# A change to a kernel

A Trainium2 kernel in Tile for eight cores. Each change is traced through the code before it is run; then its result is given, and at the end why.

## The inputs

From the reference program:

~~~python
D_MODEL = 1024
BATCH = 1
SEQ = 256
DEPTH = 4
N_MIXERS = 3
N_A = (DEPTH + 2) // 3
N_B = (DEPTH + 1) // 3
N_C = DEPTH // 3
BLOCK = 128
N_META = 16
PAD = BLOCK - N_META
NEG = -1e30
DEEPNORM_ALPHA = (2.0 * DEPTH) ** 0.25
DEEPNORM_BETA = (8.0 * DEPTH) ** -0.25
LN_EPS = 1e-5
RMS_EPS = 1e-6
FOX_HEADS = 16
FOX_HEAD_DIM = 64
FOX_GATE_BIAS = 4.0
SWA_Q_HEADS = 16
SWA_KV_HEADS = 2
SWA_HEAD_DIM = 64
WINDOW = 128
ROPE_THETA = 500000.0
ROPE_DIM = SWA_HEAD_DIM // 4
MLA_HEADS = 16
MLA_Q_LORA = 384
MLA_KV_LORA = 256
MLA_NOPE = 64
MLA_ROPE = 32
MLA_V = 64
MLA_ROPE_THETA = 10000.0
D_FF = 2816
CONV_W = 3
kernel_name = "hybrid_fox_swa_mla_convffn_trunk"
~~~

The reference program's inputs, by name, type and shape, before any split over the cores:

~~~text
x: bfloat16 [1, 256, 1024]
meta_tokens: bfloat16 [16, 1024]
ln1_g: bfloat16 [4, 1024]
ln1_b: bfloat16 [4, 1024]
ln2_g: bfloat16 [4, 1024]
ln2_b: bfloat16 [4, 1024]
fox_w_in: bfloat16 [2, 1024, 3088]
fox_b_f: bfloat16 [2, 16]
fox_w_o: bfloat16 [2, 1024, 1024]
swa_w_in: bfloat16 [1, 1024, 1280]
swa_sinks: bfloat16 [1, 16]
swa_w_o: bfloat16 [1, 1024, 1024]
mla_w_a: bfloat16 [1, 1024, 672]
mla_g_q: bfloat16 [1, 384]
mla_g_kv: bfloat16 [1, 256]
mla_w_uq: bfloat16 [1, 384, 1536]
mla_w_ukv: bfloat16 [1, 256, 2048]
mla_w_o: bfloat16 [1, 1024, 1024]
ffn_w_in: bfloat16 [4, 1024, 5632]
ffn_conv_w: bfloat16 [4, 3, 5632]
ffn_conv_b: bfloat16 [4, 5632]
ffn_w_out: bfloat16 [4, 2816, 1024]
~~~

## The kernel

This version passes the check below. Lines that stand in the diff are not repeated here, as marked.

~~~python
import math
import numpy as np
import ml_dtypes
from concourse import mybir
import concourse.bass as bass
G = [list(range(8))]
bf = mybir.dt.bfloat16
hf = mybir.dt.float16
f32 = mybir.dt.float32
AF = mybir.ActivationFunctionType
OP = mybir.AluOpType
AX = mybir.AxisListType
CH = [(0, 144), (144, 128)]
ALPHA = 8.0 ** 0.25
BIG = 1e30
FW = [128, 128, 96]
def input_shard_spec():
    ax = ("core_a", "core_b", "hbm")
    return {
        "x": (None, None, ax),
        "meta_tokens": (None, ax),
        "ln1_g": (None, ax), "ln1_b": (None, ax), "ln2_g": (None, ax), "ln2_b": (None, ax),
        "fox_b_f": (None, ax),
        "fox_w_o": (None, None, ax),
        "swa_sinks": (None, ax),
        "swa_w_o": (None, None, ax),
        "mla_w_uq": (None, None, ax),
        "mla_w_ukv": (None, None, ax),
        "mla_w_o": (None, None, ax),
        "ffn_w_out": (None, None, ax),
    }
def _consts():
    b = ml_dtypes.bfloat16
    i = np.arange(128)
    causal = np.where(i[None, :] <= i[:, None], 0.0, BIG)
    q2 = np.zeros((128, 144))
    for h in (0, 32):
        for r in range(16):
            q2[h + r] = np.where(np.arange(144) <= 128 + r, 0.0, BIG)
    sw = np.full((128, 272), BIG)
    for r in range(128):
        q = 144 + r
        k = np.arange(272)
        sw[r] = np.where((k <= q) & ((k < 16) | (q - k < 128)), 0.0, BIG)
    s0 = np.zeros((128, 128)); s0[[0, 32, 64]] = 1
    s1 = np.zeros((128, 128)); s1[[1, 33, 65]] = 1
    sq = np.zeros((128, 128)); sq[[0, 32, 64], 0:16] = 1; sq[[1, 33, 65], 32:48] = 1
    rs = np.zeros((128, 128))
    for h in (0, 64):
        for m in range(16):
            rs[h + (m + 8) % 16, h + m] = 1
    rm = np.zeros((128, 128))
    kd = np.zeros((128, 128)); kr = np.zeros((128, 128))
    for h in (0, 32):
        for m in range(32):
            rm[h + (m + 16) % 32, h + m] = 1
            kd[96 + m, h + m] = 1
            kr[96 + (m + 16) % 32, h + m] = 1
    eye = np.eye(128)
    cb = np.concatenate([eye, causal, s0, s1, sq, rs, rm, kd, kr, q2, sw], axis=1).astype(b)
    t = np.arange(272, dtype=np.float32)
    def tab(dim, theta):
        inv = np.float32(theta) ** (-np.arange(0, dim, 2, dtype=np.float32) / dim)
        ang = t[:, None] * inv[None, :].astype(np.float32)
        return np.cos(ang).astype(np.float32).T, np.sin(ang).astype(np.float32).T
    c, s = tab(16, 500000.0)
    C1 = np.ones((128, 272), np.float32); S1 = np.zeros((128, 272), np.float32)
    for h in (0, 64):
        C1[h:h + 8] = c; C1[h + 8:h + 16] = c
        S1[h:h + 8] = -s; S1[h + 8:h + 16] = s
    c, s = tab(32, 10000.0)
    C2 = np.ones((128, 272), np.float32); S2 = np.zeros((128, 272), np.float32)
    for h in (0, 32):
        C2[h:h + 16] = c; C2[h + 16:h + 32] = c
        S2[h:h + 16] = -s; S2[h + 16:h + 32] = s
    cf = np.stack([C1, S1, C2, S2], axis=1).astype(np.float32)
    return np.ascontiguousarray(cb), np.ascontiguousarray(cf)
def kernel(tc, ins, outs):
    nc = tc.nc
    V, C, P, PE, SP = nc.vector, nc.scalar, nc.gpsimd, nc.tensor, nc.sync
    pid = nc.partition_id()
    cbn, cfn = _consts()
    cb_d = nc.inline_tensor(cbn, name="cb_tab")
    cf_d = nc.inline_tensor(cfn, name="cf_tab")
    from contextlib import ExitStack
    with ExitStack() as es:
        pool = es.enter_context(tc.sbuf_pool(name="const", bufs=1))
        wk = es.enter_context(tc.sbuf_pool(name="work", bufs=1))
        wk2 = es.enter_context(tc.sbuf_pool(name="work2", bufs=2))
        pu = es.enter_context(tc.psum_pool(name="pu", bufs=3))
        psS = es.enter_context(tc.psum_pool(name="pss", bufs=2))
        pst = es.enter_context(tc.psum_pool(name="pst", bufs=1))
        psy = es.enter_context(tc.psum_pool(name="psy", bufs=2))
# ... lines 94 to 99 stand in the diff
            if key != tag:
# ... lines 101 to 115 stand in the diff
        xs = sb([128, 2, 128], bf, "xs")
# ... lines 117 to 125 stand in the diff
        sel0, sel1, selq = cb[:, 256:384], cb[:, 384:512], cb[:, 512:640]
        rot_s, rot_m, kdup, krot = cb[:, 640:768], cb[:, 768:896], cb[:, 896:1024], cb[:, 1024:1152]
# ... lines 128 to 133 stand in the diff
        cin = sb([16, 2, 352], bf, "cin")
        for s in range(2):
            C.dma_start(out=cin[0:12, s, :], in_=ins["ffn_conv_w"].rearrange("l j n -> (l j) n")[:, bass.ds(pid * 352 + s * 2816, 352)])
            C.dma_start(out=cin[12:16, s, :], in_=ins["ffn_conv_b"][:, bass.ds(pid * 352 + s * 2816, 352)])
        gin = sb([5, 128], bf, "gin")
        C.dma_start(out=gin[0:3, :], in_=ins["mla_g_q"][0].rearrange("(k p) -> k p", p=128))
        C.dma_start(out=gin[3:5, :], in_=ins["mla_g_kv"][0].rearrange("(k p) -> k p", p=128))
        bfi = sb([2, 2], bf, "bfi")
        C.dma_start(out=bfi[:], in_=ins["fox_b_f"].rearrange("j h -> h j"))
        ski = sb([2, 1], bf, "ski")
        C.dma_start(out=ski[:], in_=ins["swa_sinks"].rearrange("j h -> h j"))
        W = {}
        loads = []
        def kview(ap):
            return ap.rearrange("(k p) n -> p k n", p=128)
        def add_load(out, in_):
# ... lines 150 to 180 stand in the diff
            W["swa_q"], W["swa_k"], W["swa_v"] = q, k, v
            add_load(q[:], w[:, :, bass.ds(pid * 128, 128)])
            kv = nc.s_assert_within((pid >> 2) * 64, min_val=0, max_val=64)
            add_load(k[:, :, 0:64], w[:, :, bass.ds(kv + 1024, 64)])
            add_load(k[:, :, 64:128], w[:, :, bass.ds(kv + 1024, 64)])
            add_load(v[:], w[:, :, bass.ds(kv + 1152, 64)])
        def mla_w():
            t = sb([128, 8, 128], bf, "mla_a"); W["mla_a"] = t
            hi = pid >> 2
            lo = pid & 3
            off = nc.s_assert_within(pid * 128 - hi * lo * 128 + hi * (lo > 0) * 32, min_val=0, max_val=544)
# ... lines 192 to 198 stand in the diff
            w = kview(ins["mla_w_ukv"][0])
            t = sb([128, 2, 2, 128], bf, "mla_ukv"); W["mla_ukv"] = t
            for h in range(2):
                for s in range(2):
                    add_load(t[:, :, s, h * 64:h * 64 + 64], w[:, :, h * 128 + s * 64:h * 128 + s * 64 + 64])
# ... lines 204 to 212 stand in the diff
        def emit_loads(n, after=None):
            for _ in range(n):
                if lpos[0] >= len(loads):
                    return
                o, i = loads[lpos[0]]
                lpos[0] += 1
# ... lines 219 to 225 stand in the diff
        nc.gpsimd.memset(ones1[:], 1.0)
        onesf = sb([128, 128], f32, "onesf")
        nc.gpsimd.memset(onesf[:], 1.0)
        eps_ln = sb([128, 1], f32, "eps_ln")
        nc.gpsimd.memset(eps_ln[:], 1e-5)
        eps_rms = sb([128, 1], f32, "eps_rms")
        nc.gpsimd.memset(eps_rms[:], 1e-6)
        hown = [sb([128, T], f32, f"hown{c}") for c, (t0, T) in enumerate(CH)]
        pt = PT()
        PE.transpose(pt[:, 0:16], xm[:, :], ident[0:16, 0:16])
        PE.transpose(pt[:, 16:144], xs[:, 0, :], ident)
        PE.transpose(pt[:, 144:272], xs[:, 1, :], ident)
        H = [None, None]
        def ag(c, pairs, pattern="R p f -> S p R f", stream=None):
            st = stream or f"s{c}"
            with tc.collective(replica_groups=G, shared_outs=[o for o, _ in pairs], sems=len(pairs), stream=st) as cc:
                incs = [cc.remote_dma_broadcast_einops(o, i, remote_sem=s, repeat=pattern)
                        for (o, i), s in zip(pairs, cc.sems)]
                trig = cc.last_trigger
                for (o, i), s, n in zip(pairs, cc.sems, incs):
                    cc.wait_inc(s, n, acquire=[o])
            return trig
        def new_H(c, hb):
            T = CH[c][1]
            H[c] = tw([128, 8, T], hf, "H", c)
# ... lines 251 to 259 stand in the diff
        for s in range(2):
            for i in range(3):
                PE.transpose(pt[0:FW[i], 16 + (s * 3 + i) * 16:32 + (s * 3 + i) * 16], cin[:, s, i * 128:i * 128 + FW[i]], ident[0:16, 0:16])
        PE.transpose(pt[:, 112:117], gin[:, :], ident[0:5, 0:5])
        V.tensor_copy(lnc[:], pt[:, 0:16])
        cwc = sb([128, 2, 3, 16], f32, "cwc")
        ncb = sb([128, 3, 4], f32, "ncb")
        gcol = sb([128, 5], f32, "gcol")
        for i in range(3):
            for s in range(2):
                V.tensor_copy(cwc[0:FW[i], s, i, :], pt[0:FW[i], 16 + (s * 3 + i) * 16:32 + (s * 3 + i) * 16])
            V.tensor_scalar(out=ncb[0:FW[i], i, :], in0=cwc[0:FW[i], 0, i, 12:16], scalar1=-1.0, scalar2=None, op0=OP.mult)
        V.tensor_copy(gcol[:], pt[:, 112:117])
        bff = sb([2, 2], f32, "bff")
        V.tensor_copy(bff[:], bfi[:])
        sink = sb([128, 1], bf, "sink")
        nc.gpsimd.memset(sink[:], 0.0)
        V.tensor_scalar(out=sink[0:2, :], in0=ski[:], scalar1=-1.0, scalar2=None, op0=OP.mult)
        qp = [[sb([128, 128], hf, f"qp{c}{h}") for h in range(2)] for c in range(2)]
        qz = sb([128, 128], hf, "qz")
# ... lines 280 to 303 stand in the diff
            for k in range(n):
                mm(ps[:, 0:T], wfn(k), rfn(k), k == 0, k == n - 1)
        def split_q(c, dst, dz, rows, wr):
            for h in range(2):
                r = rows[h]
                wr(dst[c][h][r, 0:128], r, slice(0, 128), h)
                if c == 0:
                    wr(dz[r, h * 32:h * 32 + 16], r, slice(128, 144), h)
        R64 = [slice(0, 64), slice(64, 128)]
        R32 = [slice(0, 32), slice(32, 64)]
        def evac_v(s, c, lhs, nk, wv, nw):
            tiles = [(0, slice(0, 128)), (1, slice(128, 144))] if c == 0 else [(2, slice(0, 128))]
            for kt, sl in tiles:
                n = sl.stop - sl.start
                ps = PU()
                for k in range(nk):
                    mm(ps[0:n, 0:nw], lhs(k, sl), wv(k), k == 0, k == nk - 1)
                C.copy(out=vp[s][0][kt][0:n, 0:64], in_=ps[0:n, 0:64])
                V.tensor_copy(vp[s][1][kt][0:n, 64:128], ps[0:n, nw - 64:nw])
        def softmax_tail(c, S, ncol, Pt, extra):
            mn = tw([128, 1], f32, "mn", c)
            V.tensor_reduce(out=mn[:], in_=S[:, 0:ncol + extra], axis=AX.X, op=OP.min)
            den = tw([128, 1], f32, "den", c)
# ... lines 327 to 333 stand in the diff
            nq = len(qparts)
            osb = tw([128, T], hf, "osb", c)
            o = PY()
            def scores(S, off, qsel, bsel, chunks, mask):
                first = True
                base = off
                for cc in chunks:
                    Tc = CH[cc][1] if mask != "q1" else 128
                    for i in range(nq):
                        mm(S[:, base:base + Tc], qsel(i), kparts[cc][i][:, 0:Tc], first, False)
                        first = False
                    if bias:
                        mm(S[:, base:base + Tc], bsel, crow[cc][:, 0:Tc], False, False)
                    base += Tc
                if swa:
                    mm(S[:, base:base + 1], bsel, sink[:], False, False)
                if mask == "q1":
                    mm(S[:, off:off + 128], ident, causal, False, True)
                elif mask == "q2":
                    mm(S[:, off:off + 144], ident, maskq2, False, True)
                elif swa:
                    mm(S[:, off:off + 272], ident, masksw, False, True)
                else:
                    mm(S[:, off + 144:off + 272], ident, causal, False, True)
            if c == 0:
                Pm = [tw([128, 130], hf, f"pA{h}", c) for h in range(2)]
                for h in range(2):
                    S = PS()
                    scores(S, 0, lambda i: qparts[i][0][c][h][:], SEL[h], [0], "q1")
# ... lines 363 to 369 stand in the diff
                for h in range(2):
                    PE.transpose(pt[:, h * 128:h * 128 + 128], Pm[h][:, 0:128], identh)
                PE.transpose(pt[:, 256:384], pz[:, 0:128], identh)
                PE.transpose(pt[:, 384:512], pz[:, 128:256], identh)
                pT = tw([128, 4, 128], hf, "pTA", c)
                V.tensor_copy(pT[:, 0:2, :], pt[:, 0:256].rearrange("p (a b) -> p a b", a=2))
                C.copy(out=pT[:, 2:4, :], in_=pt[:, 256:512].rearrange("p (a b) -> p a b", a=2))
                for h in range(2):
                    mm(o[:, 0:128], vp[vs][h][0][:], pT[:, h, :], h == 0, h == 1)
                n = 0
                for h in range(2):
                    for k in range(2):
                        mm(o[:, 128:144], vp[vs][h][k][:], pT[:, 2 + k, h * 32:h * 32 + 16], n == 0, n == 3)
                        n += 1
            else:
                n = 0
                for h in range(2):
# ... lines 387 to 393 stand in the diff
                    PE.transpose(pt[:, 256:384], Pb[:, 144:272], identh)
                    pT = tw([128, 3, 128], hf, f"pTB{h}", c)
                    (V.tensor_copy if h else C.copy)(pT[:], pt[:, 0:384].rearrange("p (a b) -> p a b", a=3))
                    for k in range(3):
                        mm(o[:, 0:128], vp[vs][h][k][:], pT[:, k, :], n == 0, n == 5)
                        n += 1
            V.tensor_copy(osb[:], o[:, 0:T])
            return osb
        def ln_and_gather(c, y_ps, gi, last=False):
            T = CH[c][1]
            y = tw([128, T], f32, "y", c)
# ... lines 405 to 418 stand in the diff
            C.activation(out=m2[:], in_=p2[:, 0:T], func=AF.Square)
            yc = tw([128, T], f32, "yc", c)
            V.tensor_tensor(out=yc[:], in0=y[:], in1=p2[:, 0:T], op=OP.subtract)
# ... lines 422 to 445 stand in the diff
        def fox(c, l, j):
# ... lines 447 to 453 stand in the diff
            C.activation(out=ax[:], in_=ax[:], func=AF.Exp, scale=-1.0)
            C.activation(out=ax[:], in_=ax[:], func=AF.Ln, bias=1.0)
            V.tensor_scalar(out=xg[:], in0=xg[:], scalar1=0.0, scalar2=None, op0=OP.min)
            cr = crf[c]
            V.tensor_tensor_scan(out=cr[:], data0=xg[:], data1=ax[:], initial=(0.0 if c == 0 else crf[0][:, 143:144]), op0=OP.add, op1=OP.subtract)
            V.tensor_copy(crow[c][0:2, :], cr[:])
            r1 = tw([2, T], f32, "r1", c)
            V.tensor_tensor(out=r1[:], in0=cr[:], in1=crow[c][0:2, :], op=OP.subtract)
            md = tw([2, T], bf, "md", c)
            V.tensor_copy(md[:], r1[:])
            V.tensor_copy(crow[c][32:34, :], md[:])
# ... lines 465 to 476 stand in the diff
            t0, T = CH[c]
            h = H[c]
            kT = KT[l % 2]
            qb = tw([128, 2, T], hf, "qb", c)
            q = PU()
            proj(q, lambda k: W["swa_q"][:, k, :], lambda k: h[:, k, :], 8, T)
            V.tensor_scalar(out=qb[:, 0, :], in0=q[:, 0:T], scalar1=-0.125, scalar2=None, op0=OP.mult)
            kp = PU()
            proj(kp, lambda k: W["swa_k"][:, k, :], lambda k: h[:, k, :], 8, T)
            C.copy(out=qb[:, 1, :], in_=kp[:, 0:T])
            r = PU()
            mm(r[:, 0:2 * T], rot_s, qb[:].rearrange("p a t -> p (a t)"), True, True)
            u = tw([128, 2, T], f32, "ru", c); w = tw([128, 2, T], f32, "rw", c)
            for i in range(2):
                V.tensor_tensor(out=u[:, i, :], in0=r[:, i * T:i * T + T], in1=cf[:, 1, t0:t0 + T], op=OP.mult)
                P.tensor_tensor(out=w[:, i, :], in0=qb[:, i, :], in1=cf[:, 0, t0:t0 + T], op=OP.mult)
            V.tensor_tensor(out=kT[c][:], in0=u[:, 1, :], in1=w[:, 1, :], op=OP.add)
            split_q(c, qp, qz, R64, lambda o, rr, s, hh: V.tensor_tensor(out=o, in0=u[rr, 0, s], in1=w[rr, 0, s], op=OP.add))
            evac_v(l % 2, c, lambda k, sl: h[:, k, sl], 8, lambda k: W["swa_v"][:, k, :], 64)
            osb = attention(c, l % 2, [[kT[0]], [kT[1]]], [(qp, qz)], False, True)
            out_proj(c, l, osb)
        def mla(c, l):
            t0, T = CH[c]
            h = H[c]
            kT = KT[l % 2]
            sc = -(96.0 ** -0.5)
            a = PU()
            proj(a, lambda k: W["mla_a"][:, k, :], lambda k: h[:, k, :], 8, T)
# ... lines 505 to 512 stand in the diff
            rs = PU()
            for k in range(3):
                mm(rs[:, 0:T], ones1[:], sq[:, k, :], k == 0, k == 2)
            for k in range(2):
                mm(rs[:, T:2 * T], ones1[:], sq[:, 3 + k, :], k == 0, k == 1)
            rr = tw([128, 2, T], f32, "rr", c)
            C.activation(out=rr[:, 0, :], in_=rs[:, 0:T], func=AF.Ln, scale=1.0 / 384, bias=eps_rms[:])
            C.activation(out=rr[:, 1, :], in_=rs[:, T:2 * T], func=AF.Ln, scale=1.0 / 256, bias=eps_rms[:])
            C.activation(out=rr[:], in_=rr[:], func=AF.Exp, scale=-0.5)
            ln = tw([128, 5, T], hf, "ln", c)
            for k in range(5):
                V.scalar_tensor_tensor(out=ln[:, k, :], in0=lat[:, k, :], scalar=gcol[:, k:k + 1], in1=rr[:, 0 if k < 3 else 1, :], op0=OP.mult, op1=OP.mult)
            kd = PU()
            mm(kd[:, 0:T], kdup, lat[:, 5, :], True, True)
            mm(kd[:, T:2 * T], krot, lat[:, 5, :], True, True)
            ku = tw([128, 2, T], f32, "ku", c)
            V.tensor_tensor(out=ku[:, 0, :], in0=kd[:, 0:T], in1=cf[:, 2, t0:t0 + T], op=OP.mult)
            V.tensor_tensor(out=ku[:, 1, :], in0=kd[:, T:2 * T], in1=cf[:, 3, t0:t0 + T], op=OP.mult)
            V.tensor_tensor(out=KR[c][:], in0=ku[:, 0, :], in1=ku[:, 1, :], op=OP.add)
            kp = PU()
            proj(kp, lambda k: W["mla_ukv"][:, k, 0, :], lambda k: ln[:, 3 + k, :], 2, T)
            C.copy(out=kT[c][:], in_=kp[:, 0:T])
            qrp = PU()
            proj(qrp, lambda k: W["mla_uq"][:, k, 1, :], lambda k: ln[:, k, :], 3, T)
            qb = tw([128, T], hf, "mqb", c)
            V.tensor_scalar(out=qb[:], in0=qrp[:, 0:T], scalar1=sc, scalar2=None, op0=OP.mult)
            q = PU()
            proj(q, lambda k: W["mla_uq"][:, k, 0, :], lambda k: ln[:, k, :], 3, T)
            split_q(c, qp, qz, R64, lambda o, r, s, hh: V.tensor_scalar(out=o, in0=q[r, s], scalar1=sc, scalar2=None, op0=OP.mult))
            r = PU()
            mm(r[:, 0:T], rot_m, qb[:], True, True)
            u = tw([128, T], f32, "mu", c); w = tw([128, T], f32, "mw", c)
            V.tensor_tensor(out=u[:], in0=r[:, 0:T], in1=cf[:, 3, t0:t0 + T], op=OP.mult)
            V.tensor_tensor(out=w[:], in0=qb[:], in1=cf[:, 2, t0:t0 + T], op=OP.mult)
            split_q(c, qr, qrz, R32, lambda o, rr_, s, hh: V.tensor_tensor(out=o, in0=u[rr_, s], in1=w[rr_, s], op=OP.add))
            evac_v(l % 2, c, lambda k, sl: ln[:, 3 + k, sl], 2, lambda k: W["mla_ukv"][:, k, 1, :], 128)
            osb = attention(c, l % 2, [[kT[0], KR[0]], [kT[1], KR[1]]], [(qp, qz), (qr, qrz)], False, False)
            out_proj(c, l, osb)
        def ffn(c, l, last=False):
            T = CH[c][1]
# ... lines 553 to 596 stand in the diff
                if l in (0, 3):
                    fox(c, l, l // 3)
                elif l == 1:
                    swa(c, l)
                else:
                    mla(c, l)
            for c in range(2):
                fin[c] = ffn(c, l, l == 3)
        for c in range(2):
            pt = PT()
            off = 16 if c == 0 else 0
            PE.transpose(pt[:, 0:128], fin[c][:, off:off + 128], ident)
            ob = tw([128, 128], bf, "ob", c)
            V.tensor_copy(ob[:], pt[:, 0:128])
            of = tw([128, 8, 128], bf, "of", c)
            ag(c, [(of[:], ob[:, :])])
            SP.dma_start(out=outs[0][0, c * 128:c * 128 + 128, :].rearrange("p (a b) -> p a b", a=8), in_=of[:])
~~~

## The check

Each version is built for the chip and then run in the instruction-level simulator with its race detector on. The run must end, and the outputs must be finite and agree with the reference within bounds. A version can fail by a data race, a semaphore race, a deadlock, NaN or inf, wrong values, a read of memory that it has not written, or a refusal by the build. The simulator fills memory that was never written with NaN and refuses most reads of bytes that still belong to an earlier tile. Tile gives a tile its slot at its first write; tiles of one tag take their slots in the order in which the code first writes them, while other ready work may be reordered; a deadlock over slots is found when the kernel is built.

## Change 1, to the kernel above

~~~diff
--- before.py
+++ after.py
@@ -94,6 +94,7 @@
         def sb(shape, dt, name):
             return pool.tile(shape, dt, name=name)
         SHARE = {"lat": "aT0", "sq": "aT1", "ln": "aT2"}
+        ALIAS = {"ku": "ru", "rr": "rw", "mu": "fe0", "mw": "fe1"}
         def tw(shape, dt, tag, c):
             p = wk2 if tag in ("H", "hb", "srow", "yy", "mn", "den", "rec") else wk
             key = SHARE.get(tag, tag)
@@ -101,15 +102,23 @@
                 n = {"aT0": 8, "aT1": 8, "aT2": 8, "oT": 8}[key]
                 full = p.tile([128, n, CH[c][1]], dt, name=f"{tag}_{c}", tag=f"{key}_{c}")
                 return full[0:shape[0], 0:shape[1], 0:shape[2]]
+            tag = ALIAS.get(tag, tag)
             return p.tile(shape, dt, name=f"{tag}_{c}", tag=f"{tag}_{c}")
         def PU():
             return pu.tile([128, 512], f32, name="pu_t", tag="pu")
         def PS():
             return psS.tile([128, 512], f32, name="ps_t", tag="ps")
+        bank = pst.tile([128, 512], f32, name="bank")
+        bank_b = bank[:].bitcast(bf)
+        bank_h = bank[:].bitcast(hf)
+        dmy = bank[:, 256:512]
         def PT():
-            return pst.tile([128, 1024], bf, name="pt_t", tag="pt")
+            return bank_b
         def PTH():
-            return pst.tile([128, 1024], hf, name="pt_h", tag="pt")
+            return bank_h
+        def warm(src, n=4):
+            for _ in range(n):
+                PE.matmul(dmy[:, 0:src.shape[-1]], identh[:], src, start=True, stop=True)
         def PY():
             return psy.tile([128, 512], f32, name="py_t", tag="py")
         C.preload_act_table_set("natural_log_exp_and_others")
@@ -117,9 +126,10 @@
         xm = sb([16, 128], bf, "xm")
         SP.dma_start(out=xs[:], in_=ins["x"][0].rearrange("(a p) d -> p a d", p=128))
         SP.dma_start(out=xm[:], in_=ins["meta_tokens"][:, :])
+        eye = sb([128, 128], bf, "eye")
+        C.dma_start(out=eye[:], in_=cb_d[:, 0:128])
+        ident = eye[:, :]
         cb = sb([128, cbn.shape[1]], bf, "cb")
-        C.dma_start(out=cb[:], in_=cb_d[:, :])
-        ident = cb[:, 0:128]
         identh = sb([128, 128], hf, "identh")
         V.tensor_copy(identh[:], ident)
         causal = cb[:, 128:256]
@@ -128,6 +138,7 @@
         maskq2 = cb[:, 1152:1296]
         masksw = cb[:, 1296:1568]
         SEL = [sel0, sel1]
+        load_cb = lambda: C.dma_start(out=cb[:, 128:], in_=cb_d[:, 128:])
         lin = sb([16, 128], bf, "lin")
         for n, nm in enumerate(["ln1_g", "ln1_b", "ln2_g", "ln2_b"]):
             C.dma_start(out=lin[4 * n:4 * n + 4, :], in_=ins[nm][:, :])
@@ -150,31 +161,31 @@
             loads.append((out, in_))
         def fox_w(j):
             w = kview(ins["fox_w_in"][j])
+            if j == 0:
+                for nm in "fqkv":
+                    W["fox_" + nm] = sb([128, 8, 128], bf, "fox_" + nm)
+                nc.vector.memset(W["fox_f"][:], 0.0)
+            add_load(W["fox_f"][:, :, 0:2], w[:, :, bass.ds(pid * 2 + 3072, 2)])
             for nm, off in (("q", 0), ("k", 1024), ("v", 2048)):
-                t = sb([128, 8, 128], bf, f"fox_{nm}{j}")
-                W[f"fox_{nm}{j}"] = t
-                add_load(t[:], w[:, :, bass.ds(pid * 128 + off, 128)])
-            t = sb([128, 8, 128], bf, f"fox_f{j}")
-            nc.gpsimd.memset(t[:], 0.0)
-            W[f"fox_f{j}"] = t
-            add_load(t[:, :, 0:2], w[:, :, bass.ds(pid * 2 + 3072, 2)])
-            loads.insert(len(loads) - 4, loads.pop())
+                add_load(W["fox_" + nm][:], w[:, :, bass.ds(pid * 128 + off, 128)])
         def wo_w(key, ap):
             t = sb([128, 8, 128], bf, key)
             W[key] = t
-            add_load(t[:], kview(ap))
+            for a in range(0, 8, 4):
+                add_load(t[:, a:a + 4], kview(ap)[:, a:a + 4])
         def ffn_w(l):
             t = sb([128, 8, 2, 352], bf, f"win{l}")
             W[f"win{l}"] = t
             w = kview(ins["ffn_w_in"][l])
-            for o, n in ((0, 128), (128, 128), (256, 96)):
-                for s in range(2):
-                    add_load(t[:, :, s, o:o + n], w[:, :, bass.ds(pid * 352 + s * 2816 + o, n)])
+            for s in range(2):
+                for a in range(0, 8, 4):
+                    add_load(t[:, a:a + 4, s, :], w[:, a:a + 4, bass.ds(pid * 352 + s * 2816, 352)])
             t = sb([128, 8, 3, 128], bf, f"wout{l}")
             W[f"wout{l}"] = t
             w = ins["ffn_w_out"][l].rearrange("(r q) n -> q r n", r=8)
             for i in range(3):
-                add_load(t[0:FW[i], :, i, :], w[i * 128:i * 128 + FW[i]])
+                for a in range(0, 8, 4):
+                    add_load(t[0:FW[i], a:a + 4, i, :], w[i * 128:i * 128 + FW[i], a:a + 4])
         def swa_w():
             w = kview(ins["swa_w_in"][0])
             q = sb([128, 8, 128], bf, "swa_q"); k = sb([128, 8, 128], bf, "swa_k"); v = sb([128, 8, 64], bf, "swa_v")
@@ -192,7 +203,7 @@
             add_load(t[:], kview(ins["mla_w_a"][0])[:, :, bass.ds(off, 128)])
             w = kview(ins["mla_w_uq"][0])
             t = sb([128, 3, 2, 128], bf, "mla_uq"); W["mla_uq"] = t
-            nc.gpsimd.memset(t[:, :, 1, :], 0.0)
+            nc.vector.memset(t[:, :, 1, :], 0.0)
             for h in range(2):
                 add_load(t[:, :, 0, h * 64:h * 64 + 64], w[:, :, h * 96:h * 96 + 64])
                 add_load(t[:, :, 1, h * 32:h * 32 + 32], w[:, :, h * 96 + 64:h * 96 + 96])
@@ -204,9 +215,9 @@
         cf = sb([128, 4, 272], f32, "cf")
         fox_w(0); wo_w("wo0", ins["fox_w_o"][0]); ffn_w(0)
         n_init = len(loads)
-        add_load(cf[:], cf_d[:, :, :])
+        add_load(cf[:, 0:2], cf_d[:, 0:2, :])
         swa_w(); wo_w("wo1", ins["swa_w_o"][0]); ffn_w(1)
-        mla_w(); wo_w("wo2", ins["mla_w_o"][0]); ffn_w(2)
+        add_load(cf[:, 2:4], cf_d[:, 2:4, :]); mla_w(); wo_w("wo2", ins["mla_w_o"][0]); ffn_w(2)
         fox_w(1); wo_w("wo3", ins["fox_w_o"][1]); ffn_w(3)
         lpos = [0]
         SYNC = mybir.DependencyInfo(mybir.DependencyClass.Sync, mybir.DependencyReason.DATA)
@@ -219,7 +230,7 @@
                 d = SP.dma_start(out=o, in_=i)
                 if after is not None:
                     tc.add_manual_dep(d.ins, after.ins.name, SYNC, reason="pace")
-        emit_loads(5)
+        emit_loads(3)
         onesb = sb([128, 128], bf, "onesb")
         nc.gpsimd.memset(onesb[:], 1.0 / 1024)
         ones1 = sb([128, 128], bf, "ones1")
@@ -251,9 +262,12 @@
             return ag(c, [(H[c][:], hb[:, :])])
         for c, (t0, T) in enumerate(CH):
             hb = tw([128, T], hf, "hb", c)
-            V.tensor_copy(hb[:], pt[:, t0:t0 + T])
+            hcp = V.tensor_copy(hb[:], pt[:, t0:t0 + T])
             new_H(c, hb)
             C.copy(out=hown[c][:], in_=hb[:])
+            if c == 0:
+                emit_loads(1, hcp)
+                load_cb()
         lnc = sb([128, 16], f32, "lnc")
         pt = PT()
         PE.transpose(pt[:, 0:16], lin[:, :], ident[0:16, 0:16])
@@ -280,24 +294,39 @@
         qr = [[sb([128, 128], hf, f"qr{c}{h}") for h in range(2)] for c in range(2)]
         qrz = sb([128, 128], hf, "qrz")
         for t in (*qp[0], *qp[1], qz, *qr[0], *qr[1], qrz):
-            nc.gpsimd.memset(t[:], 0.0)
+            nc.vector.memset(t[:], 0.0)
         vp = [[[sb([128, 128], hf, f"vp{s}{h}{k}") for k in range(3)] for h in range(2)] for s in range(2)]
         for s in range(2):
             for h in range(2):
                 for k in range(3):
-                    nc.gpsimd.memset(vp[s][h][k][:], 0.0)
+                    (nc.vector if s else nc.gpsimd).memset(vp[s][h][k][:], 0.0)
         pz = sb([128, 256], hf, "pz")
-        nc.gpsimd.memset(pz[:], 0.0)
+        nc.vector.memset(pz[:], 0.0)
         crow = [sb([128, T], bf, f"crow{c}") for c, (t0, T) in enumerate(CH)]
         for t in crow:
-            nc.gpsimd.memset(t[:], 0.0)
+            nc.vector.memset(t[:], 0.0)
         stt = [[sb([128, 2 * T], f32, f"st{c}{s}") for s in range(2)] for c, (t0, T) in enumerate(CH)]
         for c in range(2):
             for s in range(2):
                 nc.gpsimd.memset(stt[c][s][:], 0.0)
         stn = [0, 0]
-        halo = sb([128, 2, 6, 2], hf, "halo")
-        nc.gpsimd.memset(halo[:], 0.0)
+        U = sb([128, 6, 276], hf, "U")
+        nc.vector.memset(U[:, :, 0:2], 0.0)
+        dg = [[sb([128, 3, 128], bf, f"dg{l}{i}") for i in range(6)] for l in range(4)]
+        pool_jobs = []
+        def dg_job(l, si, j):
+            s_, i_ = si // 3, si % 3
+            n = FW[i_]
+            P.tensor_scalar(out=dg[l][si][0:n, j, 0:n], in0=ident[0:n, 0:n], scalar1=cwc[0:n, s_, i_, l * 3 + j:l * 3 + j + 1], scalar2=None, op0=OP.mult)
+        for l in range(4):
+            for i in range(3):
+                for s_ in range(2):
+                    for j in range(3):
+                        pool_jobs.append((l, s_ * 3 + i, j))
+        def run_jobs(n):
+            for _ in range(n):
+                if pool_jobs:
+                    dg_job(*pool_jobs.pop(0))
         def mm(o, l, r, start, stop):
             PE.matmul(o, l, r, start=start, stop=stop, skip_group_check=False)
         def proj(ps, wfn, rfn, n, T):
@@ -327,7 +356,7 @@
             C.activation(out=Pt[:, 0:ncol + extra], in_=S[:, 0:ncol + extra], func=AF.Exp, bias=mn[:], scale=-1.0, accum_out=den[:])
             rec = tw([128, 1], f32, "rec", c)
             V.reciprocal(rec[:], den[:])
-            V.tensor_scalar(out=Pt[:, 0:ncol], in0=Pt[:, 0:ncol], scalar1=rec[:], scalar2=None, op0=OP.mult)
+            return V.tensor_scalar(out=Pt[:, 0:ncol], in0=Pt[:, 0:ncol], scalar1=rec[:], scalar2=None, op0=OP.mult)
         def attention(c, vs, kparts, qparts, bias, swa):
             T = CH[c][1]
             extra = 1 if swa else 0
@@ -363,7 +392,7 @@
                     softmax_tail(c, S, 128, Pm[h], extra)
                 S = PS()
                 scores(S, 0, lambda i: qparts[i][1][:], selq, [0], "q2")
-                softmax_tail(c, S, 144, pz, extra)
+                emit_loads(2, softmax_tail(c, S, 144, pz, extra))
                 if swa:
                     V.memset(pz[:, 144:145], 0.0)
                 pt = PTH()
@@ -387,7 +416,9 @@
                     S = PS()
                     scores(S, 0, lambda i: qparts[i][0][c][h][:], SEL[h], [0, 1], "b")
                     Pb = tw([128, 274], hf, f"pB{h}", c)
-                    softmax_tail(c, S, 272, Pb, extra)
+                    sm = softmax_tail(c, S, 272, Pb, extra)
+                    if h:
+                        emit_loads(2, sm)
                     pt = PTH()
                     PE.transpose(pt[:, 0:128], Pb[:, 0:128], identh)
                     PE.transpose(pt[:, 128:256], Pb[:, 128:256], identh)
@@ -405,14 +436,16 @@
             V.scalar_tensor_tensor(out=y[:], in0=hown[c][:], scalar=ALPHA, in1=y_ps[:, 0:T], op0=OP.mult, op1=OP.add)
             yy = tw([128, 2, T], bf, "yy", c)
             C.activation(out=yy[:, 1, :], in_=y[:], func=AF.Square)
-            V.tensor_copy(yy[:, 0, :], y[:])
+            emit_loads(1, V.tensor_copy(yy[:, 0, :], y[:]))
             p1 = PY()
             mm(p1[:, 0:2 * T], onesb[:], yy[:].rearrange("p a t -> p (a t)"), True, True)
             srow = tw([1, 2 * T], f32, "srow", c)
-            V.tensor_copy(srow[:], p1[0:1, 0:2 * T])
+            C.copy(out=srow[:], in_=p1[0:1, 0:2 * T])
             st = stt[c][stn[c] % 2]
             stn[c] += 1
             ag(c, [(st[0:8, :], srow[:, :])], "R p f -> S (R p) f")
+            warm(yy[:, 0, :], 6)
+            run_jobs(2)
             p2 = PY()
             mm(p2[:, 0:2 * T], onesf[:], st[:], True, True)
             m2 = tw([128, T], f32, "m2", c)
@@ -422,24 +455,25 @@
             var = tw([128, T], f32, "var", c)
             V.tensor_tensor(out=var[:], in0=p2[:, T:2 * T], in1=m2[:], op=OP.subtract)
             C.activation(out=var[:], in_=var[:], func=AF.Ln, bias=eps_ln[:])
-            C.activation(out=var[:], in_=var[:], func=AF.Exp, scale=-0.5)
+            emit_loads(2, C.activation(out=var[:], in_=var[:], func=AF.Exp, scale=-0.5))
             V.tensor_tensor(out=yc[:], in0=yc[:], in1=var[:], op=OP.mult)
             hb = tw([128, T], bf if last else hf, "fb" if last else "hb", c)
             V.tensor_scalar(out=hb[:], in0=yc[:], scalar1=lnc[:, gi:gi + 1], scalar2=lnc[:, gi + 4:gi + 5], op0=OP.mult, op1=OP.add)
             if last:
                 return hb
             trig = new_H(c, hb)
-            V.tensor_scalar(out=hown[c][:], in0=yc[:], scalar1=lnc[:, gi:gi + 1], scalar2=lnc[:, gi + 4:gi + 5], op0=OP.mult, op1=OP.add)
+            warm(hb[:, :])
+            run_jobs(3)
+            P.tensor_scalar(out=hown[c][:], in0=yc[:], scalar1=lnc[:, gi:gi + 1], scalar2=lnc[:, gi + 4:gi + 5], op0=OP.mult, op1=OP.add)
             return trig
         def out_proj(c, l, osb):
             T = CH[c][1]
             oT = tw([128, 8, T], hf, "oT", c)
-            trig = ag(c, [(oT[:], osb[:, :])])
-            emit_loads(2, trig)
+            ag(c, [(oT[:], osb[:, :])])
+            warm(osb[:, :])
             y = PY()
             proj(y, lambda k: W[f"wo{l}"][:, k, :], lambda k: oT[:, k, :], 8, T)
-            trig = ln_and_gather(c, y, l)
-            emit_loads(2, trig)
+            ln_and_gather(c, y, l)
         KT = [[sb([128, T], hf, f"kT{p}{c}") for c, (t0, T) in enumerate(CH)] for p in range(2)]
         KR = [sb([128, T], hf, f"kR{c}") for c, (t0, T) in enumerate(CH)]
         crf = [sb([2, T], f32, f"crf{c}") for c, (t0, T) in enumerate(CH)]
@@ -447,7 +481,7 @@
             T = CH[c][1]
             h = H[c]
             g = PU()
-            proj(g, lambda k: W[f"fox_f{j}"][:, k, :], lambda k: h[:, k, :], 8, T)
+            proj(g, lambda k: W["fox_f"][:, k, :], lambda k: h[:, k, :], 8, T)
             xg = tw([2, T], f32, "xg", c); ax = tw([2, T], f32, "ax", c)
             V.tensor_scalar(out=xg[:], in0=g[0:2, 0:T], scalar1=bff[:, j:j + 1], scalar2=None, op0=OP.add)
             C.activation(out=ax[:], in_=xg[:], func=AF.Abs)
@@ -465,12 +499,12 @@
             V.tensor_tensor(out=crow[c][64:66, :], in0=r1[:], in1=md[:], op=OP.subtract)
             kT = KT[l % 2]
             kp = PU()
-            proj(kp, lambda k: W[f"fox_k{j}"][:, k, :], lambda k: h[:, k, :], 8, T)
+            proj(kp, lambda k: W["fox_k"][:, k, :], lambda k: h[:, k, :], 8, T)
             C.copy(out=kT[c][:], in_=kp[:, 0:T])
             q = PU()
-            proj(q, lambda k: W[f"fox_q{j}"][:, k, :], lambda k: h[:, k, :], 8, T)
+            proj(q, lambda k: W["fox_q"][:, k, :], lambda k: h[:, k, :], 8, T)
             split_q(c, qp, qz, R64, lambda o, r, s, hh: V.tensor_scalar(out=o, in0=q[r, s], scalar1=-0.125, scalar2=None, op0=OP.mult))
-            evac_v(l % 2, c, lambda k, sl: h[:, k, sl], 8, lambda k: W[f"fox_v{j}"][:, k, :], 128)
+            evac_v(l % 2, c, lambda k, sl: h[:, k, sl], 8, lambda k: W["fox_v"][:, k, :], 128)
             osb = attention(c, l % 2, [[kT[0]], [kT[1]]], [(qp, qz)], True, False)
             out_proj(c, l, osb)
         def swa(c, l):
@@ -505,8 +539,8 @@
             lb = tw([128, T], hf, "lb", c)
             V.tensor_copy(lb[:], a[:, 0:T])
             lat = tw([128, 8, T], hf, "lat", c)
-            trig = ag(c, [(lat[:], lb[:, :])])
-            emit_loads(2, trig)
+            ag(c, [(lat[:], lb[:, :])])
+            warm(lb[:, :])
             sq = tw([128, 5, T], bf, "sq", c)
             C.activation(out=sq[:, 0:3, :], in_=lat[:, 0:3, :], func=AF.Square)
             V.tensor_tensor(out=sq[:, 3:5, :], in0=lat[:, 3:5, :], in1=lat[:, 3:5, :], op=OP.mult)
@@ -553,44 +587,49 @@
             h = H[c]
             win, wout = W[f"win{l}"], W[f"wout{l}"]
             acts = []
+            t0 = CH[c][0]
             for i in range(3):
                 n = FW[i]
-                ys = []
+                u = PU()
                 for s in range(2):
-                    u = PU()
-                    mm(u[0:n, 0:2], identh[0:n, 0:n], halo[0:n, c, s * 3 + i, :], True, True)
                     for k in range(8):
-                        mm(u[0:n, 2:2 + T], win[:, k, s, i * 128:i * 128 + n], h[:, k, :], k == 0, k == 7)
-                    cw = lambda j: cwc[0:n, s, i, l * 3 + j:l * 3 + j + 1]
-                    y = tw([128, T], f32, f"fy{s}{i}", c)
-                    C.activation(out=y[0:n], in_=u[0:n, 2:2 + T], func=AF.Copy, scale=cw(2))
-                    if c == 0:
-                        C.copy(out=halo[0:n, 1, s * 3 + i, :], in_=u[0:n, T:T + 2])
-                    V.scalar_tensor_tensor(out=y[0:n], in0=u[0:n, 1:1 + T], scalar=cw(1), in1=y[0:n], op0=OP.mult, op1=OP.add)
-                    V.scalar_tensor_tensor(out=y[0:n], in0=u[0:n, 0:T], scalar=cw(0), in1=y[0:n], op0=OP.mult, op1=OP.add)
-                    ys.append(y)
+                        mm(u[0:n, s * T:s * T + T], win[:, k, s, i * 128:i * 128 + n], h[:, k, :], k == 0, k == 7)
+                uv = u[0:n, 0:2 * T].rearrange("p (s t) -> p s t", s=2)
+                ud = U[0:n, i:i + 4:3, 2 + t0:2 + t0 + T]
+                if i == 1:
+                    V.tensor_copy(ud, uv)
+                elif i == 0:
+                    C.copy(out=ud, in_=uv)
+                else:
+                    C.copy(out=ud[:, 0], in_=uv[:, 0])
+                    V.tensor_copy(ud[:, 1], uv[:, 1])
+                y = PS()
+                for s in range(2):
+                    for j in range(3):
+                        mm(y[0:n, s * T:s * T + T], dg[l][s * 3 + i][0:n, j, 0:n], U[0:n, s * 3 + i, t0 + j:t0 + j + T], j == 0, j == 2)
+                yg, yv = y[0:n, 0:T], y[0:n, T:2 * T]
                 e = tw([128, T], f32, f"fe{i}", c)
-                C.activation(out=e[0:n], in_=ys[0][0:n], func=AF.Exp, scale=-1.0, bias=ncb[0:n, i, l:l + 1])
+                C.activation(out=e[0:n], in_=yg, func=AF.Exp, scale=-1.0, bias=ncb[0:n, i, l:l + 1])
                 C.activation(out=e[0:n], in_=e[0:n], func=AF.Ln, bias=1.0)
                 C.activation(out=e[0:n], in_=e[0:n], func=AF.Exp, scale=-1.0)
-                V.scalar_tensor_tensor(out=e[0:n], in0=ys[0][0:n], scalar=cwc[0:n, 0, i, 12 + l:13 + l], in1=e[0:n], op0=OP.add, op1=OP.mult)
+                V.scalar_tensor_tensor(out=e[0:n], in0=yg, scalar=cwc[0:n, 0, i, 12 + l:13 + l], in1=e[0:n], op0=OP.add, op1=OP.mult)
                 act = tw([128, T], hf, f"fa{i}", c)
-                V.scalar_tensor_tensor(out=act[0:n], in0=ys[1][0:n], scalar=cwc[0:n, 1, i, 12 + l:13 + l], in1=e[0:n], op0=OP.add, op1=OP.mult)
+                ai = V.scalar_tensor_tensor(out=act[0:n], in0=yv, scalar=cwc[0:n, 1, i, 12 + l:13 + l], in1=e[0:n], op0=OP.add, op1=OP.mult)
+                if i == 1:
+                    emit_loads(2, ai)
                 acts.append(act)
             aT = [tw([128, 8, T], hf, f"aT{i}", c) for i in range(3)]
-            trig = ag(c, [(aT[i][0:FW[i]], acts[i][0:FW[i], :]) for i in range(3)])
-            emit_loads(2, trig)
+            ag(c, [(aT[i][0:FW[i]], acts[i][0:FW[i], :]) for i in range(3)])
+            warm(acts[1][:, :], 6)
             y = PY()
             m = 0
             for i in range(3):
                 for r in range(8):
                     mm(y[:, 0:T], wout[0:FW[i], r, i, :], aT[i][0:FW[i], r, :], m == 0, m == 23)
                     m += 1
-            res = ln_and_gather(c, y, 8 + l, last)
-            if not last:
-                emit_loads(2, res)
-            return res
-        emit_loads(n_init - 5)
+            return ln_and_gather(c, y, 8 + l, last)
+        emit_loads(n_init - 4)
+        run_jobs(18)
         fin = [None, None]
         for l in range(4):
             for c in range(2):
~~~

### Trace

1. Hunks in order.
 - `ALIAS`: tags ku→ru, rr→rw, mu→fe0, mw→fe1 in `wk`.
 - `bank`: one PSUM tile in `pst`; `PT`/`PTH` become bitcast views, `dmy` its fp32 columns 256:512, and `warm` writes matmuls there.
 - `eye` holds the identity; `cb[:, 128:]` loads later on the scalar queue.
 - fox weights: one set of four tiles for both layers; wo, win, wout and cf loads are split differently.
 - Several memsets move from gpsimd to vector.
 - `emit_loads` calls move and hang on compute instructions.
 - `halo` goes, `U` [128,6,276] fp16 and 24 `dg` tiles come; `dg_job` runs on gpsimd.
 - `srow` copy moves to scalar, `hown` update to gpsimd.
 - ffn: the convolution becomes three diagonal matmuls into a `PS()` tile.

2. Aliases. ku and ru are both `[128, 2, T]` f32, as are rr and rw; mu, mw and fe are `[128, T]` f32. In `mla`, the four use four different tags. `ru` and `rw` belong to `swa` (layer 1), `fe` to `ffn`, whose calls come after both mixers. With one buffer per tag and c, each first write waits only on readers that stand earlier in the code. No cycle forms.

3. PSUM count: pu 3, pss 2, pst 1, psy 2, which is 8 banks of 2 KiB. The transposes reach 16-bit column 512 at most (`pt[:, 384:512]`), bytes 0 to 1023. `warm` writes fp32 columns 256 to 256+144, bytes 1024 to 1599. The bytes are disjoint, but the bank is the same.

4. Can a warm matmul on PE run while vector or scalar reads a transpose from `bank`? Those would collide on hardware: the Trainium skill's PSUM page says any two engines on one bank and quadrant do, even on different columns. Here `bank` is one tile, so the accesses are of one tensor, and Tile serializes same-bank pairs of two engines in a tensor. PE against PE needs only queue order here, since every stationary operand used on this bank starts at partition 0; matmuls complete in program order.

 Each warm has `start=True`, which clears the bank's written bits. No accumulation group lives in this bank, since transposes overwrite and finish alone. Nothing reads `dmy`.

5. Warm sources: `yy[:, 0, :]` is written over all 128 partitions just before; `osb`, `lb` and `hb` likewise. `acts[1]` has n=128, so `act[0:n]` covers `acts[1][:, :]` (index 2, with 96 rows, would not). T is at most 144, inside `dmy`. Mixed fp16 stationary and bf16 moving is the pairing type already met in `proj` (bf16 weights, fp16 `h`).

6. `cb[:, 0:128]` is now never written. Who reads it? `ident = eye[:, :]` took the only use; all other slices start at 128 or above. `load_cb()` is called in the c=0 trip of the first loop, ahead of every attention call, so each mask and selector has its writer first.

7. Load numbering. fox_w(0): 4 (0–3); wo0: 2 (4–5); ffn_w(0): 4+6 (6–15). So `n_init` is 16. cf[0:2] is 16; swa 17–20; wo1 21–22; ffn1 23–32; cf[2:4] 33; mla 1+4+4 is 34–42; wo2 43–44; ffn2 45–54; fox_w(1) 55–58; wo3 59–60; ffn3 61–70. Total 71.

8. Emission. `emit_loads(3)` gives 0–2, `emit_loads(1, hcp)` gives 3, and `emit_loads(n_init - 4)` gives 4–15. A mixer then emits 2 in attention (c=0 after `pz`, c=1 at h=1) plus 1+2 in `ln_and_gather`, so 5. An ffn emits 2 at i=1 plus 3, so 5. That is 20 per layer.
 - Before layer 1: 36 out; it needs up to 32.
 - Before layer 2: 56 out; it needs up to 54.
 - Before layer 3: all 71 are out (71 < 76).
 Every weight is written before its first read.

9. Does the shared fox set get overwritten too early? Load 55 goes out in the last emission of layer 1, 56–58 in layer 2. The layer 0 reads precede them in the code, and the same tile makes a write-after-read dependency. `fox_f` columns 2:128 stay at the single vector memset's zero; loads touch only 0:2.

10. Pacing deps: each hangs a sync DMA on an instruction already traced, so every edge points backward in the code. This leaves no local cycle.

11. `U`: column 2+t holds u[t]; columns 0:2 are zero. Tap j reads `t0 + j`, meaning u[t+j-2], the same shift as the removed `cw(2)`, `cw(1)`, `cw(0)` forms. For c=1, t0=144, columns 144 and 145 are u[142], u[143] from c=0 of the same layer; last read column is 273 < 276. `i:i+4:3` picks i and i+3, matching `s * 3 + i`; at i=2 it is 2 and 5. Rows 96–127 of these are neither written nor read. The next layer's c=0 write waits on c=1's reads of columns 144 and 145, which it overwrites.

12. PSUM in ffn: `u` uses 2T = 288 fp32 columns, 1152 bytes. The s=0 group ends at k=7 before s=1 starts; `y` likewise at j=2. So a `start` clears bits of a closed group only. The vector ops take one PSUM input each (`yg` or `yv`) with `e` in SBUF.

13. `dg` jobs: 18 per layer, ordered l first. `run_jobs(18)` covers layer 0. Each non-last LN runs 2+3, 20 per layer: 38 before layer 1 (36 needed), 58 before layer 2 (54 needed), 78 against 72 before layer 3. `cwc[..., l * 3 + j]` matches the flat `(l j)` rows of `cin`. Operands of both new gpsimd forms are SBUF, so no PSUM ban applies. Diagonal values come from bf16 and return to bf16 exactly; `u` is rounded to fp16, a small relative error.

14. Space, bytes per partition, small tiles rounded to 32.
 - const: inputs, `eye` and `cb` 6400; fox and wo 16384; win 45056; wout 24576; swa 5120; mla 4608; cf 4352; ones and eps 1088; hown 1088; small columns 608; qp/qr 2560; vp 3072; pz 512; crow 544; stt 4352; U 3328; dg 18432; KT, KR, crf 2720. Sum 144800.
 - work: aT and oT 17408; ru, rw 4352; fe, fa 4896; xg, ax, r1, md 3808; qb, mqb, lb 2176; P and pT tiles 4288; osb 544; y, m2, yc, var 4352; fb 544; ob, of 4608. Sum 46976.
 - work2 doubled: H 8704, hb 1088, srow 4352, yy 2176, scalars 384. Sum 16704.
 Total 208480. The Trainium skill's SBUF page gives 224 KiB less 16 KiB, 212992. It fits with about 4,300 spare.

15. `hown` on gpsimd: reads `yc` and `lnc`, and the next reader is vector in the following LN; Tile supplies the wait. The moved memsets keep their place ahead of the loads and writes into the same tiles.

16. Weighing. No step reached a fault. The riskiest new access is the warm write into the bank that vector and scalar read; `bank = pst.tile([128, 512], f32, name="bank")` closes it, because every view is of one tracked tile. Residual doubt lies in tracking through `bitcast` and the tight SBUF total. The forecast is a pass.

Verdict before the run: it passes the check (chance of passing: 83 in 100).

### Result

The version passed the check.

## Why change 1 passed

A near version was refused by the build:

~~~text
ValueError: Not enough space for pool "psy" with 4 kb per partition, max_allocated=0 in MemoryType.PSUM. There was 1 banks left
Pool allocated at kernel.py:102
~~~

From that version to this one:

~~~diff
--- before.py
+++ after.py
@@ -109,9 +109,12 @@
         def PS():
             return psS.tile([128, 512], f32, name="ps_t", tag="ps")
+        bank = pst.tile([128, 512], f32, name="bank")
+        bank_b = bank[:].bitcast(bf)
+        bank_h = bank[:].bitcast(hf)
+        dmy = bank[:, 256:512]
         def PT():
-            return pst.tile([128, 512], bf, name="pt_t", tag="pt")
+            return bank_b
         def PTH():
-            return pst.tile([128, 512], hf, name="pt_h", tag="pt")
-        dmy = pst.tile([128, 256], f32, name="dmy", tag="dmy")
+            return bank_h
         def warm(src, n=4):
             for _ in range(n):
~~~

The change adds warm-up matmuls that need PSUM of their own, and PSUM is where it could most easily have broken. The code's pools ask for 3 (`pu`), 2 (`psS`), 1 (`pst`) and 2 (`psy`) banks: exactly the 8 banks of 2 KiB per partition that the PSUM page gives.

The near version put the warm target in its own tag, `dmy = pst.tile([128, 256], f32, name="dmy", tag="dmy")`. Its 1 KiB is padded to a whole bank, so `pst` took two. `pu`, `psS` and `pst` then held 7, and the message reports the rest: `psy` wants 4 kb, two banks, and "There was 1 banks left".

Here `bank = pst.tile([128, 512], f32, name="bank")` is the only tile of `pst`. `PT()` and `PTH()` return views of it and `dmy = bank[:, 256:512]` is its upper half. Transposes end at byte 1023 and warm matmuls start at byte 1024, so no data is overwritten.

Sharing one bank makes PE writes and vector or scalar reads potential collisions. As one tracked tile, same-bank accesses of two engines are serialized, and the passing run is consistent with that. Behaviour on a chip: not run.

The trace in hindsight. The forecast was right. Steps 3 and 4 decided it: eight banks counted, disjoint byte ranges, one tracked tile.

Step 14 holds: with small tiles rounded to 32, "scalars 384" for the doubled `mn`, `den`, `rec` is right (6 tiles, 32 bytes, two buffers), and "P and pT tiles 4288" recounts: pA 2×260→576, pB 2×548→1152, pTA 1024, pTB 2×768=1536, sum 4288. Step 11 is false in a term: it says rows 96–127 of indices 2 and 5 are not written, but `nc.vector.memset(U[:, :, 0:2], 0.0)` writes columns 0 and 1 of every row; the matmuls read only rows 0:n there, so nothing follows from it. 

The residual doubts, tracking through `bitcast` and the SBUF total, are settled by the run for the builder and simulator only. Step 14's sum recounts in full from the printed lines and the diff.

To carry over. When a change adds a PSUM scratch target to a kernel whose pools already take all 8 banks, count a new tag as at least a whole bank per buffer, however small its tile; if it shares a bank instead, check that byte ranges are disjoint, that no accumulation group lives in this bank, that every stationary operand used on this bank starts at partition 0, and that all views come from one tracked tile.
